# A change to a kernel

A Trainium2 kernel in Tile. Each change is traced through the code before it is run; then its result is given, and at the end why.

## The inputs

From the reference program:

~~~python
D_MODEL = 1024
BATCH = 1
SEQ = 128
DEPTH = 2
DEC_BATCH = 1
DEC_SEQ = 512
PAST_LEN = 128
GRID_W = 64
N_AB = (DEPTH + 1) // 2
N_CD = DEPTH // 2
N_MOD = 9
D_FF = 2816
NORM_EPS = 1e-6
SHORT_CONV = 3
A_HEAD = 64
A_HEADS = 8
A_WIDTH = A_HEADS * A_HEAD
A_DECAY_LORA = 64
A_ICLR_LORA = 64
A_GATE_LORA = 128
A_GN_EPS = 64e-5
A_SPLITS = (A_WIDTH, 2 * A_WIDTH, 3 * A_WIDTH, 3 * A_WIDTH + 2 * A_DECAY_LORA, 3 * A_WIDTH + 2 * A_DECAY_LORA + 2 * A_ICLR_LORA)
A_COLS = A_SPLITS[-1] + A_GATE_LORA
B_HEADS = 4
B_DK = 128
B_DV = 128
B_WIDTH = B_HEADS * B_DV
B_CHUNK = 64
B_COLS = 4 * B_WIDTH + 4 * B_HEADS
AB_COLS = A_COLS + B_COLS
C_HEADS = 8
C_Q_RANK = 384
C_KV_RANK = 256
C_NOPE = 64
C_ROPE = 32
C_V = 64
C_WIDTH = C_HEADS * C_V
C_COLS = C_Q_RANK + C_KV_RANK + C_ROPE
ROPE_BASE = 10000.0
Q_BLOCK = 128
D_WIDTH = 512
D_ORDER = 2
D_BANDS = 16
D_EMB = 1 + 2 * D_BANDS
D_FILTER_HIDDEN = 64
D_DECAY_TARGET = 1e-2
D_FAST_PCT = 0.3
D_SLOW_PCT = 1.5
~~~

The reference program's inputs, by name, type and shape:

~~~text
x_prompt: float32 [1, 128, 1024]
x_sample: float32 [1, 512, 1024]
state_rwkv: float32 [1, 1, 2, 8, 64, 64]
state_gdn: float32 [1, 1, 2, 4, 128, 128]
cache_ckv: float32 [1, 1, 128, 256]
cache_kpe: float32 [1, 1, 128, 32]
c: float32 [1, 1024]
c_ctx: float32 [1024]
w_mod: float32 [2, 1024, 9216]
b_mod: float32 [2, 9216]
norm_ffn1: float32 [2, 1024]
norm_mix: float32 [2, 1024]
norm_ffn2: float32 [2, 1024]
ffn1_w_gu: float32 [2, 1024, 5632]
ffn1_w_down: float32 [2, 2816, 1024]
ffn2_w_gu: float32 [2, 1024, 5632]
ffn2_w_down: float32 [2, 2816, 1024]
w_out: float32 [2, 1024, 1024]
ab_w_in: float32 [1, 1024, 3984]
rwkv_mu: float32 [1, 1920]
rwkv_w0: float32 [1, 2, 512]
rwkv_w_up: float32 [1, 2, 64, 512]
rwkv_a0: float32 [1, 2, 512]
rwkv_a_up: float32 [1, 2, 64, 512]
rwkv_g_up: float32 [1, 128, 512]
rwkv_k_k: float32 [1, 512]
rwkv_k_a: float32 [1, 512]
rwkv_r_k: float32 [1, 8, 64]
rwkv_ln_w: float32 [1, 512]
rwkv_ln_b: float32 [1, 512]
gdn_conv: float32 [1, 3, 1536]
gdn_a_log: float32 [1, 2, 4]
gdn_dt_bias: float32 [1, 2, 4]
gdn_norm: float32 [1, 128]
cd_w_in: float32 [1, 1024, 2208]
mla_q_norm: float32 [1, 384]
mla_w_uq: float32 [1, 384, 768]
mla_kv_norm: float32 [1, 256]
mla_w_ukv: float32 [1, 256, 1024]
hy_conv: float32 [1, 3, 1536]
hy_w1: float32 [1, 33, 64]
hy_b1: float32 [1, 64]
hy_w2: float32 [1, 64, 64]
hy_b2: float32 [1, 64]
hy_w3: float32 [1, 64, 2048]
hy_freq: float32 [1, 2, 64]
hy_bias: float32 [1, 2, 512]
final_norm: float32 [1024]
~~~

## The kernel

This version passes the check below. Parts that the changes do not touch are left out, as marked.

~~~python
import math
import numpy as np
import concourse.bass as bass
import concourse.tile as tile
from concourse import mybir
F32 = mybir.dt.float32
F32R = mybir.dt.float32r
AF = mybir.ActivationFunctionType
ALU = mybir.AluOpType
PSUM = bass.MemoryType.PSUM
DRAM = bass.MemoryType.DRAM
P = 128
# ... lines 13 to 16 left out
H = T // 2
KD = D // P
# ... lines 19 to 21 left out
NG = 5
# ... lines 23 to 26 left out
NSB = 7
# ... lines 28 to 30 left out
HID = ("hidh0", "hidl0", "hidh1", "hidl1")
# ... lines 32 to 34 left out
CH = 64
NCH = T // CH
# ... lines 37 to 90 left out
def _hyena_consts():
# ... lines 92 to 94 left out
    for L, order in ((LP, np.arange(LP)), (LS, _evenodd())):
# ... lines 96 to 98 left out
        lin = np.append(f(1e-4) * (f(1) - step) + f(15) * step, f(15)).astype(f)
        ang = f(2.0 * math.pi / L) * t[:, None] * lin
        feats.append(np.concatenate([tn[:, None], np.cos(ang), -np.sin(ang)], 1).astype(f)[order].T)
        lo, hi = math.log(1e-2) / 1.5, math.log(1e-2) / 0.3
        step = np.arange(511, dtype=f) / f(511)
        deltas = np.abs(np.append(f(lo) * (f(1) - step) + f(hi) * step, f(hi)).astype(f))
        win.append(np.exp(-tn[:, None] * deltas).astype(f)[order])
# ... lines 106 to 127 left out
def _pack(i):
# ... lines 129 to 166 left out
    gate = np.full(P, -1)
    for s in range(2):
        for d in range(2):
            for hh in range(4):
                gate[64 * s + 32 * d + hh] = base + 2048 + 8 * d + 4 * s + hh
    lst = [gate]
    for hh in range(4):
# ... lines 174 to 218 left out
class K:
    def __init__(self, tc, I, O):
        self.tc, self.nc, self.I, self.O = tc, tc.nc, I, O
# ... lines 222 to 236 left out
    def t(self, pool, shape, tag, dt=F32, bufs=None):
        bufs = self.bufs.setdefault((id(pool), tag), bufs)
        kw = {} if bufs is None else {"bufs": bufs}
        return pool.tile(shape, dt, tag=tag, name=self.name(tag), **kw)
    def mm(self, out, lhsT, rhs, start=True, stop=True):
        self.nc.tensor.matmul(out=out, lhsT=lhsT, rhs=rhs, start=start, stop=stop)
    def ps(self, tag="mm"):
        return self.psum.tile([P, 512], F32, tag=tag, name=self.name("ps"), bufs=self.tags[tag])
# ... lines 245 to 250 left out
    def mark(self, what):
        self.marks.append((self.n, what))
    def fetch(self):
        while self.bg and self.steps and len(self.fetched) < (self.mbufs + 1) // 4:
            self.steps -= 1
            key, load, use = self.bg.pop(0)
            self.fetched.append((key, load(), use))
# ... lines 258 to 265 left out
    def settle(self):
        if self.turn is not None:
# ... lines 268 to 304 left out
    def banks(self, **tags):
        if self.psum is not None:
# ... lines 307 to 310 left out
    def open_x(self, src):
        self.xp = self.pool(self.name("xp"), reuse_waits="tile")
        self.x = [self.t(self.xp, [P, KD, H], f"x{c}") for c in range(2)]
        if src is not None:
            self.load_x(src)
        self.np = self.pool(self.name("np"), bufs=2, reuse_waits="tile")
    def load_x(self, src, halves=(0, 1)):
        for c in halves:
# ... lines 319 to 328 left out
    def mod_items(self, l, j):
# ... lines 330 to 334 left out
        def load(k):
            def go():
                out = []
                for kk in (k, k + 1):
                    for c in range(0, D, 2 * W):
                        w = self.t(self.mp, [P, 2 * W], "wmod", bufs=self.mbufs)
                        nc.sync.dma_start(out=w, in_=self.I["wmod"][l, j, kk, :, c:c + 2 * W])
                        out.append(w)
# ... lines 343 to 355 left out
        def fin():
            r = self.t(self.np, [P, H], "nsq")[:, :W]
            nc.scalar.copy(out=r, in_=at["q"][:, :W])
# ... lines 359 to 379 left out
    def load_split(self, ap, k, m=P, to=None):
        nc = self.nc
        w = self.t(self.wp, [P, KD, P], "wr", bufs=NWR)[:, :k, :m]
        if to is None:
# ... lines 384 to 386 left out
        nc.scalar.copy(out=wh, in_=w)
        nc.vector.tensor_sub(out=wl, in0=w, in1=wh.bitcast(F32))
        return wh, wl
    def split(self, hi, lo, x):
        self.nc.scalar.copy(out=hi, in_=x)
        self.nc.vector.tensor_sub(out=lo, in0=x, in1=hi.bitcast(F32))
    def mm3(self, out, w, x, k, c0=0, n=H, order=None):
        last = 3 * k - 1
        i = 0
        for kk in order or range(k):
            for a, b in ((w[0], x[0]), (w[0], x[1]), (w[1], x[0])):
                self.mm(out, a[:, kk], b[:, kk, c0:c0 + n], start=i == 0, stop=i == last)
                i += 1
    def start_norm(self, l=None, j=None, gname=None, keep=False):
        if not keep:
            self.nacc, self.nr = [None, None], [None, None]
        if l is None:
# ... lines 404 to 416 left out
    def stat_end(self, c, tag="mm"):
# ... lines 418 to 421 left out
        nc.scalar.activation(out=r, in_=q[:, :H], func=AF.Sqrt, scale=1.0 / D, bias=self.eps)
        nc.vector.reciprocal(out=r, in_=r)
    def finish_norm(self, tag="mm", ks=range(KD), raw=None):
        if self.nr[1] is None:
# ... lines 426 to 428 left out
    def modulate(self, c, k, raw=None):
        nc = self.nc
        r = self.nr[c]
        if self.h is None:
            x = self.x[c]
            nc.vector.scalar_tensor_tensor(out=x[:, k], in0=x[:, k], scalar=self.col("fin", k), in1=r, op0=ALU.mult, op1=ALU.mult)
            if k % 2 == 1:
                nc.sync.dma_start(out=self.O["y"][c, :, k - 1:k + 1], in_=x[:, k - 1:k + 1])
            return
        xn = self.t(self.np, [P, H], "nx" if raw is None or k % 2 else "nsq", bufs=None if raw is not None and k % 2 == 0 else NX)
# ... lines 439 to 441 left out
        for cond, a, b in self.spans(c):
            A, B = self.nA[:, cond, k:k + 1], self.nB[:, cond, k:k + 1]
            nc.vector.scalar_tensor_tensor(out=xn[:, a:b], in0=self.x[c][:, k, a:b], scalar=A, in1=r[:, a:b], op0=ALU.mult, op1=ALU.mult)
            if raw:
                nc.scalar.activation(out=raw[k // (KD // 2)][:, k % (KD // 2), a:b], in_=xn[:, a:b], func=AF.Identity, bias=B)
                continue
            nc.scalar.activation(out=xn[:, a:b], in_=xn[:, a:b], func=AF.Identity, bias=B)
        if raw is None:
            nc.scalar.copy(out=hi, in_=xn)
            (nc.vector if c else nc.gpsimd).tensor_tensor(out=lo, in0=xn, in1=hi.bitcast(F32), op=ALU.subtract)
    def residual(self, q, c, d, gate):
        for cond, a, b in self.spans(c):
            self.nc.vector.scalar_tensor_tensor(out=self.x[c][:, d, a:b], in0=q[:, a:b], scalar=gate[:, cond, d:d + 1],
                                                in1=self.x[c][:, d, a:b], op0=ALU.mult, op1=ALU.add)
    def branch(self, weight, x, n, gate, nxt, keep, order=None):
# ... lines 457 to 462 left out
        if nk:
            room = [self.t(pool, [P, KD, H] if cols is None else cols, g, F32R) for g in tags]
            flat = [r.rearrange("p a b -> p (a b)") for r in room]
        for c in range(2):
# ... lines 467 to 469 left out
            for i, d in enumerate(ds):
# ... lines 471 to 479 left out
                self.residual(q, c, d, gate)
# ... lines 481 to 486 left out
        if self.h is None:
            self.finish_norm()
    def quarters(self, fp, room):
# ... lines 490 to 494 left out
        part = [self.t(fp, [P, K2, H], f"b{i}", F32R) for i in range(6)]
        for r, k in ((r0a, top), (r0b, bot)):
            nc.gpsimd.tensor_tensor(out=r, in0=hi0[:, k].bitcast(F32), in1=lo0[:, k].bitcast(F32), op=ALU.add)
        def split(to, r):
            hi = nc.scalar.copy(out=to[0], in_=r)
            lo = v.tensor_sub(out=to[1], in0=r, in1=to[0].bitcast(F32))
            return to, hi, lo
        B = {"11": (hi0[:, top], lo0[:, top]), "21": (hi0[:, bot], lo0[:, bot])}
        self.finish_norm(ks=range(K2), raw=(r1a, r1b))
        hi1, lo1 = self.h[1]
        after = lambda i: self.tc.issue_after(i.ins)
# ... lines 506 to 508 left out
        B["t1"], hi, lo = split(part[:2], r0a)
        with after(hi), after(lo):
# ... lines 511 to 513 left out
            B["t2"], hi, lo = split(part[2:4], r0a)
        with after(hi), after(lo):
            B["t3"], hi, lo = split(part[4:], r1a)
        with after(hi), after(lo):
            B["t4"], hi, lo = split((hi1[:, top], lo1[:, top]), r0b)
            B["22"], hi, lo = split((hi1[:, bot], lo1[:, bot]), r1b)
        return B
    def ffn(self, l, w, nxt):
# ... lines 522 to 525 left out
        gate = self.mods[l, 3 * j + 2]
# ... lines 527 to 538 left out
        def parts(*raws):
            wh, wl = (self.t(self.wp, [P, KD, P], g, F32R) for g in ("wh", "wl"))
            at = 0
            for r, eng in raws:
                n = r.shape[1]
                hi, lo = wh[:, at:at + n], wl[:, at:at + n]
                nc.scalar.copy(out=hi, in_=r)
# ... lines 546 to 553 left out
        def first(f):
# ... lines 555 to 557 left out
            nc.scalar.copy(out=p1, in_=q)
# ... lines 559 to 561 left out
        def strip(f, B, put):
            V, G = nc.vector, nc.gpsimd
            g, a11, a12 = load(f, 0)
            _, a21, a22 = load(f, 1)
            S = [self.t(fp, [P, n, P], f"S{i}") for i, n in enumerate((K2, KD, K2))]
            s1, s2, s3, s4 = S[0], S[1][:, :K2], S[1][:, K2:], S[2]
# ... lines 568 to 577 left out
            (s1, a22), (s2, s3), (s4,) = parts((s1, G), (a22, V)), parts((S[1], V)), parts((s4, G))
            u3, c = (self.t(self.np, [P, H], g, bufs=b) for g, b in (("nsq", None), ("nx", NX)))
            if f not in early:
                p1 = product(a11, B["11"])
                nc.scalar.copy(out=u, in_=p1)
                add(g0, product(a12, B["21"]), u)
            nc.scalar.activation(out=g0, in_=g0, func=AF.Silu)
            p5 = product(s1, B["t1"])
            add(u, product(s2, B["t2"]), u)
            add(u3, product(s3, B["t3"]), u)
            add(c, p5, u3)
            add(u, p5, u)
            add(u3, product(a22, B["t4"]), u3)
            V.tensor_mul(out=u3, in0=u3, in1=g0)
            put(0, u3)
            add(u, product(s4, B["22"]), u)
# ... lines 594 to 596 left out
        for gi, (fa, fb) in enumerate(FGROUPS):
            n = fb - fa
            if gi == 0:
                for f in range(NE):
                    first(f)
                    if f == 0:
                        B = self.quarters(fp, lambda: [self.t(fp, [P, NG, H], g) for g in HID])
            hid = [self.t(fp, [P, NG, H], g, F32R) for g in HID]
            hid = [hid[:2], hid[2:]]
            for f in range(fa, fb):
                strip(f, B, lambda c, s: self.split(hid[c][0][:, f - fa], hid[c][1][:, f - fa], s))
# ... lines 608 to 614 left out
            for d in range(KD):
                ww = self.load_split(wd[d, :, fa:fb], n)
                for c in range(2):
                    q = self.ps()
                    self.mm3(q[:, :H], ww, hid[c], n)
                    self.residual(q, c, d, gate)
# ... lines 621 to 625 left out
        self.branch(lambda d: wd[d, :, fa:fb], hid, n, gate, nxt, (self.hp, ("hh", "hl"), None, KD * H // (n * P)))
        self.flush()
        self.close(fp)
    def padded(self, q, pp):
        nc = self.nc
        nc.scalar.copy(out=pp[:, 1:1 + LP], in_=q[0][:, :LP])
        nc.scalar.copy(out=pp[:, 2 + LP:2 + H], in_=q[0][:, LP:H])
        nc.scalar.copy(out=pp[:, 2 + H:2 + T], in_=q[1][:, :H])
    def pads(self, pool, n):
        out = []
        for i in range(n):
# ... lines 637 to 639 left out
            out.append(pp)
# ... lines 641 to 657 left out
    def rsqrt_cols(self, pool, src, eps, tag="t", scale=1.0):
        nc = self.nc
        r = self.t(pool, [P, T], tag)
        for c in range(2):
            nc.scalar.activation(out=r[:, c * H:c * H + H], in_=src[c][:, :H], func=AF.Sqrt, scale=scale, bias=eps)
# ... lines 663 to 674 left out
    def spread(self, r, wide, tag):
        n = T // P
        self.nc.scalar.copy(out=wide.rearrange("p (c t) -> p c t", t=CH), in_=r.unsqueeze(2).broadcast_to([P, 2 * n, CH]))
        for a in range(0, n, 4):
# ... lines 679 to 682 left out
            yield slice(P * a, P * b), q[:, :P * (b - a)]
    def invert_blocks(self, eng, L, X, j0, tmp):
        n = 32
        np_, nj = X.shape[:2]
        for s in range(j0, n - 1):
# ... lines 688 to 690 left out
            eng.tensor_tensor(out=tm, in0=L[s // 16][:, s % 16, t].unsqueeze(1).broadcast_to([np_, a, b]),
                              in1=X[:, :a, s].unsqueeze(2).broadcast_to([np_, a, b]), op=ALU.mult)
            eng.tensor_tensor(out=X[:, :a, t], in0=X[:, :a, t], in1=tm, op=ALU.subtract)
# ... lines 694 to 699 left out
    def in_proj0(self, h, first):
# ... lines 701 to 710 left out
        def gate():
            q = self.strip(I["abg"][0], h)
            o = self.t(ip, [P, T], "o", bufs=2)
            for c in range(2):
                nc.scalar.copy(out=o[:, c * H:c * H + H], in_=q[c][:, :H])
# ... lines 716 to 730 left out
        def shift(i, mi, func=None):
            q = first[i] if i < 2 else self.strip(I["abr"][i], h)
# ... lines 733 to 737 left out
            for a, b, g in ((0, LP, 0), (LP, T, 1)):
                nc.scalar.activation(out=o[:, a:b], in_=p[:, a + 1 + g:b + 1 + g], func=AF.Copy, scale=omu[:, mi:mi + 1])
                nc.vector.scalar_tensor_tensor(out=o[:, a:b], in0=nb[:, a + g:b + g], scalar=hmu[:, mi:mi + 1],
                                               in1=o[:, a:b], op0=ALU.mult, op1=ALU.add)
            if func is not None:
# ... lines 743 to 753 left out
        gate()
# ... lines 755 to 760 left out
    def conv3(self, p, w, out):
        nc = self.nc
        for a, b, g in ((0, LP, 0), (LP, T, 1)):
            o = out[:, a:b]
            a, b = a + g, b + g
            nc.scalar.activation(out=o, in_=p[:, a + 1:b + 1], func=AF.Copy, scale=w[1])
            nc.vector.scalar_tensor_tensor(out=o, in0=p[:, a:b], scalar=w[0], in1=o, op0=ALU.mult, op1=ALU.add)
            nc.vector.scalar_tensor_tensor(out=o, in0=p[:, a + 2:b + 2], scalar=w[2], in1=o, op0=ALU.mult, op1=ALU.add)
    def mixers0(self, h):
        nc, I = self.nc, self.I
        self.banks(mm=4, ma=3, mt=1)
        self.mark("in0")
        first = self.early([I["abr"][0], I["abr"][1]], h, "mt")
# ... lines 774 to 776 left out
        rest = self.in_proj0(h, first)
# ... lines 778 to 809 left out
        self.banks(ma=2, mt=1, mj=1, mc=2, mg=2)
# ... lines 811 to 814 left out
        for i in range(NZ):
            z = self.t(self.rt, [P, 2, 2, P], f"Z{i}"), self.t(self.rt, [P, 2, P], f"B{i}")
            for a in z:
                nc.gpsimd.memset(a, 0.0)
            self.zeroed.append(z)
        self.halves, self.zi2 = [[[self.t(self.rt, [P, P], f"h{i}{j}{k}") for k in range(3)] for j in range(2)] for i in range(2)], 0
        for a in [a for i in self.halves for j in i for a in j]:
            nc.gpsimd.memset(a, 0.0)
        self.tc.swap_default_side()
        sets.append(self.pool("set2", bufs=1, reuse_waits="tile"))
        self.tc.swap_default_side()
        run = {}
        def advance(now, n):
# ... lines 828 to 831 left out
            while left:
                for i in list(left):
                    self.mark(f"C{i}")
                    r = next(run[i], False)
                    if r is not None:
                        left[i] -= 1
                        if r is False or not left[i]:
# ... lines 839 to 872 left out
    def rwkv_prep(self, hp, xp):
# ... lines 874 to 883 left out
        nc.scalar.activation(out=sq, in_=k, func=AF.Square, scale=kc)
# ... lines 885 to 898 left out
        L = self.t(xp, [P, 2 * NCH, CH], "L")
        eG = self.t(xp, [P, 2, NCH], "eG")
        sa = []
        for d in range(2):
# ... lines 903 to 909 left out
            sa.append((sig, a))
        PQ, ks = [], []
        for d in range(2):
            pt, qt = sa[d]
            rd = (lambda x: ch(x)) if d == 0 else (lambda x: ch(x)[:, :, ::-1])
            G = self.w()
            nc.vector.tensor_tensor_scan(out=G, data0=self.reset, data1=pt, initial=0.0, op0=ALU.mult, op1=ALU.add)
            nc.gpsimd.tensor_tensor(out=pt, in0=G, in1=pt, op=ALU.subtract)
            nc.scalar.activation(out=pt, in_=pt, func=AF.Exp, scale=-KAPPA)
# ... lines 919 to 921 left out
            nc.scalar.activation(out=rt, in_=G, func=AF.Exp, scale=-KAPPA)
# ... lines 923 to 925 left out
            nc.scalar.activation(out=G, in_=G, func=AF.Exp, scale=KAPPA)
            kd = self.t(ra, [P, T], "kd", bufs=2)
            nc.scalar.activation(out=kd, in_=qt, func=AF.Identity, scale=self.col("k_a", hp), bias=self.oka[:, hp:hp + 1])
# ... lines 929 to 932 left out
            PQ.append((ch(pt), ch(qt)))
            ks.append((kd, G))
# ... lines 935 to 939 left out
        def late():
# ... lines 941 to 943 left out
            for c0 in range(0, NCH, n):
                qs = [self.ps("ma"), self.ps("ma")]
                for i in range(n):
                    for d in range(2):
                        for hh, q in enumerate(qs):
                            hr = slice(64 * hh, 64 * hh + 64)
                            self.mm(q[64 * d:64 * d + 64, CH * i:CH * i + CH], PQ[d][1][hr, c0 + i], PQ[d][0][hr, c0 + i])
                for hh, q in enumerate(qs):
                    g = NCH * hh + c0
# ... lines 953 to 963 left out
    def inverses(self, R, G):
        nc, ra = self.nc, self.ar
        NP = NCH // 2
        RL, LT = R["L"], G["LT"]
# ... lines 968 to 974 left out
        for b in range(2):
            for u in range(2):
                nc.sync.dma_start(out=rv(dr[0])[b, u], in_=RL[quad(1 - u, b), :, cb(b)])
                for e in range(2):
                    nc.sync.dma_start(out=gv(dr[0], e)[b, u], in_=LT[quad(u, b), e, :, cb(b)])
        iv = lambda shape: self.t(ra, shape, "iv", bufs=4)
        L = [iv([nb, 16, 32]) for _ in range(2)]
# ... lines 982 to 990 left out
        for j0, nj, eng in ((0, NPOOL, nc.gpsimd), (NPOOL, 32 - NPOOL, nc.vector)):
            X = self.t(ra, [nb, nj, 32], f"X{j0}")
            flat = X.rearrange("p a b -> p (a b)")
            nc.gpsimd.memset(flat, 0.0)
            nc.gpsimd.memset(flat[:, j0::33], 1.0)
            self.invert_blocks(eng, L, X, j0, self.t(ra, [nb, 192], "inv", bufs=2))
            nc.sync.dma_start(out=dr[1][:, j0:j0 + nj], in_=X)
            xs.append((X, j0, eng))
        for i in range(2):
            xt = iv([nb, 16, 32])
            for X, j0, eng in xs:
                eng.tensor_copy(out=xt[:, :, j0:j0 + X.shape[1]], in_=X.rearrange("p s t -> p t s")[:, 16 * i:16 * i + 16])
            nc.sync.dma_start(out=dr[2][:, 16 * i:16 * i + 16], in_=xt)
        yield
        rn = iv([P, 2 * NCH, 32])
        gn = self.t(ra, [P, NP, 32], "gn")
        for b in range(2):
            for u in range(2):
                nc.sync.dma_start(out=RL[quad(1 - u, b), :, cb(b)], in_=rv(dr[1])[b, u])
                for e in range(2):
                    nc.sync.dma_start(out=LT[quad(u, b), e, :, cb(b)], in_=gv(dr[2 - e], e)[b, u])
# ... lines 1012 to 1018 left out
        for d in range(2):
# ... lines 1020 to 1023 left out
            for u in range(2):
                hi = quad(u, 1)
                nc.scalar.activation(out=zr[hi, NCH * d:NCH * d + NCH], in_=qv(qr[d], hi, NCH), func=AF.Copy, scale=-1.0)
        for c in range(NP):
            for e in range(2):
                for z in range(2):
                    lo, hi = quad(z, 1 - e), quad(z, e)
                    self.mm(qv(qg, hi, NP)[:, c], LT[lo, e, c, cb(e)], gn[lo, c])
        nc.scalar.activation(out=zg, in_=qv(qg, slice(None), NP), func=AF.Copy, scale=-1.0)
# ... lines 1033 to 1040 left out
        for c in range(NP):
            for e in range(2):
                for z in range(2):
                    lo, hi = quad(z, 1 - e), quad(z, e)
                    self.mm(qv(qg, lo, NP, 32 * NP)[:, c], zg[hi, c], LT[hi, e, c, cb(e)])
        for e in range(2):
            for z in range(2):
                lo = quad(z, 1 - e)
                nc.vector.tensor_copy(out=LT[lo, e, :, cb(e)], in_=qv(qg, lo, NP, 32 * NP))
        yield
    def chunks(self, i, R, G, ys):
        nc, I, rt = self.nc, self.I, self.rt
        S = [None, self.t(rt, [P, 2, CH], "S", bufs=NSB)]
        nc.sync.dma_start(out=S[1], in_=I["srw"][:, i].rearrange("d p v -> p d v"))
# ... lines 1055 to 1058 left out
        G["O"] = self.t(G["gp"], [P, NCH // 2, P], "O")
        for s in range(NCH - PCH):
            sets = [[(W, 1, self.gdn_step(G, PCH + s, NCH - 1 - s, W[1], s < (NCH - PCH) // 2)),
                     (S, 1, self.rwkv_step(R, y, PCH + s, NCH - 1 - s, S[1], s < (NCH - PCH) // 2))]]
            if s < PCH:
                sets.append([(W, 0, self.gdn_step(G, s, PCH - 1 - s, W[0], s < PCH // 2)),
                             (S, 0, self.rwkv_step(R, y, s, PCH - 1 - s, S[0], s < PCH // 2))])
            for runs in sets:
                while runs:
                    for run in list(runs):
                        to, j, steps = run
                        r = next(steps, False)
                        if r is False:
                            runs.remove(run)
                        elif r is not None:
                            to[j] = r
                    yield
            if s == PCH - 1:
                nc.sync.dma_start(out=self.O["s_rwkv"][:, i].rearrange("d p v -> p d v"), in_=S[0])
                for d in range(2):
                    nc.sync.dma_start(out=self.O["s_gdn"][d, i], in_=W[0][d])
            yield True
    def rwkv_step(self, X, ys, c0, c1, S, first):
        nc, rt = self.nc, self.rt
        ZD, XD, XT, eG = [X[n] for n in ("ZD", "XD", "L", "eG")]
        ident = self.con("ident")
        pair = slice(c0, NCH + c1 + 1, NCH + c1 - c0)
        hrs = [slice(64 * hh, 64 * hh + 64) for hh in range(2)]
        dc = [(0, c0), (1, c1)]
        XV = self.t(rt, [P, 2, P + CH], "XV", bufs=NXV)
        nc.sync.dma_start(out=XV, in_=XD[:, pair])
        XS, VS = XV[:, :, :P], XV[:, :, P:]
        Z, B = self.zeroed[self.zi % len(self.zeroed)]
        self.zi += 1
        for hh, hr in enumerate(hrs):
            nc.sync.dma_start(out=Z[hr, :, hh], in_=ZD[hr, pair])
        at, _ = CONST["rmask"]
        mask = self.const[:, at:at + P].unsqueeze(1).broadcast_to([P, 4, P])
        AT = self.t(rt, [P, 2, 2, P], "AT", bufs=3)
        q = self.ps("mj")
        for d, c in dc:
            self.mm(q[:, 2 * P * d:2 * P * d + 2 * P], XS[:, d], Z[:, d].rearrange("p h t -> p (h t)"))
        nc.vector.tensor_tensor(out=AT.rearrange("p d h t -> p (d h) t"), in0=q.rearrange("p (e t) -> p e t", e=4), in1=mask, op=ALU.mult)
        E = self.t(rt, [P, 2, P], "E", bufs=3)
        q = self.ps("mj")
        for d, c in dc:
            nc.tensor.transpose(out=q[:, P * d:P * d + P], in_=XS[:, d], identity=ident)
        nc.scalar.copy(out=E, in_=q[:, :2 * P].rearrange("p (d m) -> p d m", d=2))
        VU = self.t(rt, [P, 2, P], "VU", bufs=3)
        rows = [(d, c, hrs[d], hrs[1 - d]) for d, c in dc]
        for d, hr in enumerate(hrs):
            self.mm(q[hr, 2 * P:3 * P], VS[:, d], ident)
        for d, c, r, u in rows:
            nc.scalar.copy(out=VU[r, d], in_=q[r, 2 * P:3 * P])
# ... lines 1113 to 1124 stand in the diff
        q = self.ps("mc")
        for hh, hr, d, c, r, u in turns:
            self.mm(q[u, hr], XT[:, NCH * hh + c], B[:, d, hr])
        for d, c, r, u in rows:
            nc.scalar.activation(out=VU[u, d], in_=q[u, :P], func=AF.Copy, scale=-1.0)
        S2 = self.t(rt, [P, 2, CH], "S", bufs=NSB)
        for d, c in dc:
            yield
            q = self.ps("mc")
            for hr in hrs:
                self.mm(q[hr, :CH], E[:, d, hr], VU[:, d, hr])
            e = eG[:, d, c:c + 1]
            if S is None:
                nc.vector.tensor_scalar(out=S2[:, d], in0=q[:, :CH], scalar1=e, scalar2=None, op0=ALU.mult)
            else:
                Se = self.t(rt, [P, CH], "Se", bufs=4)
                nc.scalar.activation(out=Se, in_=S[:, d], func=AF.Copy, scale=e)
                nc.vector.scalar_tensor_tensor(out=S2[:, d], in0=q[:, :CH], scalar=e, in1=Se, op0=ALU.mult, op1=ALU.add)
        yield
        q = self.ps("mc")
        for d, c in dc:
            outs = [(q[hr, CH * d:CH * d + CH], hh, hr) for hh, hr in enumerate(hrs)]
            if S is not None:
                for o, hh, hr in outs:
                    self.mm(o, S[:, d], Z[:, d, hh, CH:], stop=False)
            for o, hh, hr in outs:
                self.mm(o, VU[:, d, hr], AT[:, d, hh, CH:], start=S is None)
        for d, c in dc:
            to, x = ys[:, CH * c:CH * c + CH], q[:, CH * d:CH * d + CH]
            x = x if d == 0 else x[:, ::-1]
            if first:
                nc.scalar.copy(out=to, in_=x)
            else:
                nc.vector.tensor_tensor(out=to, in0=to, in1=x, op=ALU.add)
        yield S2
    def rwkv_tail(self, hp, ys, X):
# ... lines 1161 to 1169 left out
        nc.scalar.activation(out=n2, in_=self.head_sums(sq, "mt"), func=AF.Sqrt, scale=1.0 / CH, bias=self.geps)
# ... lines 1171 to 1173 left out
        nc.scalar.activation(out=ys, in_=ys, func=AF.Identity, scale=self.col("ln_w", hp), bias=self.col("ln_b", hp))
        b2 = self.t(self.rt, [P, T], "tt", bufs=3)
        nc.sync.dma_start(out=b2, in_=X["b2"])
# ... lines 1177 to 1186 left out
    def gdn_gates(self):
        nc, gp = self.nc, self.ar
        NP = NCH // 2
# ... lines 1190 to 1199 left out
        nc.scalar.activation(out=sp, in_=sp, func=AF.Exp, scale=-1.0)
# ... lines 1201 to 1209 left out
        T_ = lambda n, k=8: self.t(gp, [P, NP, k], n)
# ... lines 1211 to 1223 left out
        eGl = self.t(gp, [P, 8, NCH], "eGl")
# ... lines 1225 to 1228 left out
        nc.sync.dma_start(out=eGl, in_=gl.rearrange("d h c -> (d h) c").unsqueeze(0).broadcast_to([P, 8, NCH]))
        eG, ko, nG, sG = T_("eGt"), T_("ko"), T_("nG"), T_("sG")
        for z in range(2):
            rr = slice(64 * z, 64 * z + 64)
            for d in range(2):
                nc.vector.tensor_tensor(out=ko[rr, :, 4 * d:4 * d + 4], in0=eGl[rr, 4 * d:4 * d + 4, z::2].rearrange("p h c -> p c h"),
                                        in1=gt[rr, :, 4 * d:4 * d + 4], op=ALU.subtract)
        nc.scalar.activation(out=ko, in_=ko, func=AF.Exp)
        nc.scalar.activation(out=eGl, in_=eGl, func=AF.Exp)
        nc.scalar.activation(out=eG, in_=gt, func=AF.Exp)
        nc.vector.tensor_scalar(out=nG, in0=eG, scalar1=-1.0, scalar2=None, op0=ALU.mult)
        for z in range(2):
            nc.vector.tensor_copy(out=sG[64 - 64 * z:128 - 64 * z], in_=eG[64 * z:64 * z + 64])
        bS, kS = [self.t(gp, [P, NCH, 4], n) for n in ("bS", "kS")]
        self.by_step(bS, bt[:, :, 0:4], bt[:, :, 4:8])
        self.by_step(kS, ko[:, :, 0:4], ko[:, :, 4:8])
        self.gate = dict(gt=gt, bt=bt, eGl=eGl, nG=nG, sG=sG, bS=bS, kS=kS)
    def by_step(self, out, fw, bw):
        nc = self.nc
        NP = NCH // 2
# ... lines 1249 to 1253 left out
    def gdn_prep(self, hh, gp):
        nc, ra, gate = self.nc, self.ar, self.gate
        ident, ones = self.con("ident"), self.con("ones")
        NP = NCH // 2
        KQ = self.t(gp, [P, NCH, 2, CH], "KQ")
        v, k = self.gw(), self.gw()
        src = lambda j: self.pd[16 + 4 * hh + j]
        for z in range(2):
            for j in range(2):
                nc.sync.dma_start(out=KQ[:, z::2, z if j else 1 - z], in_=src(j).rearrange("p (c z t) -> z p c t", z=2, t=CH)[z])
# ... lines 1264 to 1266 left out
        Vt, Kt = self.t(gp, [P, NP, P], "Vt"), self.t(gp, [P, NP, P], "Kt")
        turn = lambda q, i, x: nc.tensor.transpose(out=q[:, P * i:P * i + P], in_=x, identity=ident)
        flat = KQ.rearrange("p c a t -> p (c a t)")
        for g, m in ((0, 4), (4, 1)):
            for j in range(2):
# ... lines 1272 to 1275 left out
                if j:
                    nc.scalar.copy(out=Kt[:, g:g + m], in_=q[:, :m * P].rearrange("p (c m) -> p c m", c=m))
# ... lines 1278 to 1284 left out
        nc.scalar.activation(out=rq0, in_=rs[:, :NP], func=AF.Sqrt, scale=1.0 / P)
# ... lines 1286 to 1289 left out
        bS, kS = self.t(gp, [P, NCH], "bSh"), self.t(gp, [P, NCH], "kSh")
        for d in range(2):
            nc.gpsimd.tensor_tensor(out=bk[:, 1 - d], in0=gate["bt"][:, :, 4 * d + hh], in1=rk, op=ALU.mult)
        rS = self.t(gp, [P, NCH], "rS")
        self.by_step(rS, rk, rk)
        nc.gpsimd.tensor_tensor(out=bS, in0=rS, in1=gate["bS"][:, :, hh], op=ALU.mult)
        nc.gpsimd.tensor_tensor(out=kS, in0=bS, in1=gate["kS"][:, :, hh], op=ALU.mult)
        for g, m in ((0, 4), (4, 1)):
# ... lines 1298 to 1301 left out
            nc.vector.tensor_tensor(out=Vt[:, g:g + m], in0=qv, in1=nk[:, g:g + m].unsqueeze(2).broadcast_to([P, m, P]), op=ALU.mult)
# ... lines 1303 to 1306 left out
        for g, m in ((0, 4), (4, 1)):
            q = self.ps("mt")
            for i in range(2 * m):
                z = i % 2
                rhs = KQ[:, 2 * g + i] if z == 0 else KQ[:, 2 * g + i, ::-1]
                self.mm(q[64 * z:64 * z + 64, P * (i // 2):P * (i // 2) + P], KQ[:, 2 * g + i, z], rhs)
            qv = q[:, :m * P].rearrange("p (c j t) -> p c j t", c=m, j=2)
            nc.vector.tensor_tensor(out=kk[:, g:g + m], in0=qv[:, :, 0], in1=offd.broadcast_to([P, m, CH]), op=ALU.mult)
            nc.scalar.copy(out=kq[:, g:g + m], in_=qv[:, :, 1])
        Gb = self.gw([P, 2, NP, CH])
        for z in range(2):
            for d in range(2):
                nc.sync.dma_start(out=Gb[64 * z:64 * z + 64, 1 - d], in_=self.gd[d, hh, :, z].unsqueeze(0).broadcast_to([64, NP, CH]))
        at, _ = CONST["gneg"]
        gm = self.gw([P, 2, NP, CH])
        for d in range(2):
            for c in range(NP):
                nc.vector.scalar_tensor_tensor(out=gm[:, 1 - d, c], in0=Gb[:, 1 - d, c], scalar=gate["gt"][:, c, 4 * d + hh:4 * d + hh + 1],
                                               in1=self.const[:, at + CH * d:at + CH * d + CH], op0=ALU.subtract, op1=ALU.min)
        nc.scalar.activation(out=gm, in_=gm, func=AF.Exp)
        AQ, LT = self.t(gp, [P, 2, NP, CH], "AQ"), self.t(gp, [P, 2, NP, CH], "LT")
        kb = self.gw([P, 2, NP, CH])
        b2 = lambda x: x.unsqueeze(1).broadcast_to([P, 2, NP, CH])
        for e in range(2):
            nc.gpsimd.tensor_tensor(out=kb[:, e], in0=kk, in1=bk[:, e].unsqueeze(2).broadcast_to([P, NP, CH]), op=ALU.mult)
        nc.vector.tensor_tensor(out=LT, in0=kb, in1=gm, op=ALU.mult)
        nc.vector.tensor_tensor(out=AQ, in0=gm, in1=b2(kq), op=ALU.mult)
        return dict(KQ=KQ, Vt=Vt, Kt=Kt, AQ=AQ, LT=LT, gp=gp, rq=rq, bS=bS, kS=kS, hh=hh)
    def gdn_step(self, X, c0, c1, S, first):
        nc, rt, gate = self.nc, self.rt, self.gate
        KQ, Vt, Kt, AQ, LT, O = [X[n] for n in ("KQ", "Vt", "Kt", "AQ", "LT", "O")]
        hh = X["hh"]
        half = lambda z: slice(64 * z, 64 * z + 64)
        dcs = [(d, c, c // 2, half(c % 2), half(1 - c % 2), 4 * d + hh) for d, c in ((0, c0), (1, c1))]
        have = S[0] is not None
# ... lines 1342 to 1389 stand in the diff
        NP = NCH // 2
        o, rq = X["O"], X["rq"]
        sq = self.t(self.rt, [P, NP, P], "tt", bufs=3)
        ss = self.t(self.rt, [P, NP], "gss", bufs=2)
        for c in range(NP):
            nc.scalar.activation(out=sq[:, c], in_=o[:, c], func=AF.Square, accum_out=ss[:, c:c + 1])
        for _ in range(2):
            nc.gpsimd.tensor_tensor(out=ss, in0=ss, in1=rq, op=ALU.mult)
        nc.scalar.activation(out=ss, in_=ss, func=AF.Sqrt, scale=1.0 / P, bias=self.eps)
        nc.vector.reciprocal(out=ss, in_=ss)
        nc.gpsimd.tensor_tensor(out=ss, in0=ss, in1=rq, op=ALU.mult)
        nc.vector.tensor_tensor(out=o, in0=o, in1=ss.unsqueeze(2).broadcast_to([P, NP, P]), op=ALU.mult)
        z = self.t(self.rt, [P, T], "tt", bufs=3)
        nc.sync.dma_start(out=z, in_=self.pd[19 + 4 * hh])
        for g, m in ((0, 4), (4, 1)):
            q = self.ps("mt")
            for i in range(m):
                nc.tensor.transpose(out=q[:, P * i:P * i + P], in_=o[:, g + i], identity=self.con("ident"))
            qv = q[:, :m * P].rearrange("p (c z t) -> p c z t", c=m, z=2)
            zv = z[:, P * g:P * g + P * m].rearrange("p (c z t) -> p c z t", c=m, z=2)
            for par in range(2):
                nc.vector.scalar_tensor_tensor(out=zv[:, :, par], in0=qv[:, :, 1 - par], scalar=self.col("gnorm"),
                                               in1=zv[:, :, par], op0=ALU.mult, op1=ALU.mult)
        (nc.gpsimd if hh == 3 else nc.sync).dma_start(out=self.mixd[4 + hh], in_=z)
    def small_split(self, pool, ap, k):
        w = self.t(pool, [P, 3, P], "wr")[:, :k]
        out = [self.t(pool, [P, 3, P], g, F32R, bufs=2)[:, :k] for g in ("wh", "wl")]
        self.nc.sync.dma_start(out=w, in_=ap)
        self.split(*out, w)
        return out
    def latents(self, h, first):
        nc, I = self.nc, self.I
# ... lines 1422 to 1429 left out
        def latent(strips, n, gname, put):
            xs = []
            acc = self.t(ap, [P, T], "acc", bufs=2)
            for j in range(n):
                q = first[j] if strips else self.strip(I["cdm"][j], h)
# ... lines 1435 to 1443 left out
                xs.append(x)
            rn = self.rsqrt_cols(ap, self.both(ones, acc), self.eps, scale=1.0 / (P * n))
# ... lines 1446 to 1454 left out
        nc.sync.dma_start(out=self.O["ckv"].rearrange("k p t -> p k t"), in_=ckv[:, :, :LP])
# ... lines 1456 to 1459 left out
        nc.scalar.copy(out=kpe, in_=q[0][:32, :LP])
        nc.sync.dma_start(out=self.O["kpe"], in_=kpe)
# ... lines 1462 to 1472 left out
        for kt in range(TK // P):
# ... lines 1474 to 1480 left out
            nc.scalar.copy(out=V[:, kt], in_=q)
        self.close(ap)
    def heads(self, ap):
# ... lines 1484 to 1487 left out
        scale = 96.0 ** -0.5
        kt, qt, om, PT, S = {}, {}, {}, {}, {}
        def project(hh):
            if hh % 2 == 0:
# ... lines 1492 to 1495 left out
                for c in range(2):
                    q = self.ps()
                    self.mm3(q[:, :TK // 2], wk, (ch, cl), 2, c * (TK // 2), TK // 2)
                    for e in range(2):
                        nc.scalar.copy(out=kt[hh + e][:64, c * (TK // 2):(c + 1) * (TK // 2)], in_=q[64 * e:64 * e + 64, :TK // 2])
# ... lines 1501 to 1503 left out
            for c in range(2):
# ... lines 1505 to 1507 left out
                nc.scalar.copy(out=o[:64, cs], in_=q[:64, :H])
# ... lines 1509 to 1511 left out
        def softmax(hh, qi):
# ... lines 1513 to 1517 left out
            for i, (k0, n) in enumerate(keys):
                self.mm(ss[i][:, :n], qt[hh][:96, P * qi:P * qi + P], kt[hh][:96, k0:k0 + n])
                nc.vector.tensor_reduce(out=mx[:, i:i + 1], in_=ss[i][:, :n], axis=mybir.AxisListType.X, op=ALU.max)
            if len(keys) > 1:
                nc.vector.tensor_tensor(out=mx[:, :1], in0=mx[:, :1], in1=mx[:, 1:], op=ALU.max)
            nc.vector.tensor_scalar(out=mx[:, :1], in0=mx[:, :1], scalar1=-scale, scalar2=None, op0=ALU.mult)
            pr = S[hh, qi] = self.t(ap, [P, 2 * H], "pr", bufs=2)
            for i, (k0, n) in enumerate(keys):
                nc.scalar.activation(out=pr[:, i * H:i * H + n], in_=ss[i][:, :n], func=AF.Exp, scale=scale, bias=mx[:, :1],
# ... lines 1527 to 1531 left out
        def values(hh, qi):
            e = hh % 2
            rows = slice(64 * e, 64 * e + 64)
            pr = S.pop((hh, qi))
            if qi == 0:
# ... lines 1537 to 1542 left out
                nc.scalar.copy(out=pt, in_=q[:, :P])
                q = self.ps("tr")
                self.mm(q[rows, :P], V[:, 0, 64 * hh:64 * hh + 64], pt)
                nc.scalar.copy(out=om[hh // 2][rows, :P], in_=q[rows, :P])
# ... lines 1547 to 1553 left out
            if qi == 4 and e == 1:
# ... lines 1555 to 1558 left out
                nc.scalar.copy(out=om[hh // 2][:, P:], in_=q)
# ... lines 1560 to 1563 left out
        for i, (hh, qi) in enumerate(units):
# ... lines 1565 to 1569 left out
            if qi == 4:
                yield
    def filters(self):
# ... lines 1573 to 1590 left out
        for i in range(2):
# ... lines 1592 to 1609 left out
            if i == 0:
                yield
                load2("hw3")
                load("win")
        yield
# ... lines 1615 to 1617 left out
        for o in range(2):
# ... lines 1619 to 1622 left out
            for ts in ((0, 3), (1, 4), (2,)):
# ... lines 1624 to 1628 left out
                for t in ts:
                    for d in range(2):
                        nc.vector.tensor_tensor(out=hpm[d][:, t], in0=q[t, d], in1=W["win"][:, t], op=ALU.mult)
                    if t < 2:
# ... lines 1633 to 1635 left out
                        nc.scalar.copy(out=b, in_=a)
                yield
            bias = hb[:, o]
            for cs in range(2):
# ... lines 1640 to 1644 left out
                else:
                    nc.scalar.copy(out=g, in_=q)
                nc.sync.dma_start(out=self.hd[o, 0, cs], in_=g)
                for j in range(2):
# ... lines 1649 to 1655 left out
                    else:
                        nc.scalar.copy(out=e, in_=qe)
# ... lines 1658 to 1665 left out
                    yield
        self.close(fp)
    def hyena_in(self, h, pool):
# ... lines 1669 to 1673 left out
        for i in range(12):
# ... lines 1675 to 1680 left out
            else:
                dst = (zt, xt)[i // 4]
                for g, n in ((0, 4), (4, 1)):
# ... lines 1684 to 1692 left out
                    nc.scalar.copy(out=dst[:, g:g + n, P * (i % 4):P * (i % 4) + P], in_=q[:, :P * n].rearrange("p (t c) -> p t c", t=n))
            yield
    def hyena(self, hp):
# ... lines 1696 to 1713 left out
        def filt(o, g):
            out = []
            for cs in range(2):
                t = B_("H", 4)
                nc.sync.dma_start(out=t, in_=self.hd[o, g, cs])
                out.append(t)
            return out
        for o in range(2):
# ... lines 1722 to 1725 left out
            yield
            Y = []
            for j in range(2):
                EO = {}
                for cs in range(2):
# ... lines 1731 to 1735 left out
                    nc.scalar.copy(out=e, in_=qe)
# ... lines 1737 to 1750 left out
                Y.append(r)
                yield
# ... lines 1753 to 1788 left out
    def dump(self, name):
        if name in self.O:
            for c in range(2):
                self.nc.sync.dma_start(out=self.O[name][c], in_=self.x[c])
    def mods_now(self, l, js, beside=(), x=None):
# ... lines 1794 to 1798 left out
        for i, j in enumerate(js):
# ... lines 1800 to 1805 left out
            if x is not None:
# ... lines 1807 to 1813 left out
    def out_proj(self, l, nxt):
# ... lines 1815 to 1818 left out
        for c in range(2):
# ... lines 1820 to 1825 left out
            mix.append((hi, lo))
# ... lines 1827 to 1832 left out
        self.banks(mm=4, mx=4)
# ... lines 1834 to 1839 left out
        self.banks(mm=8)
# ... lines 1841 to 1856 left out
    def mixers1(self, h):
        self.banks(mm=4, mx=4)
        self.mark("mla")
        first = self.early([self.I["cdm"][3], self.I["cdm"][4]], h, "mx")
        self.l1 = self.pool("l1", bufs=1, reuse_waits="tile")
        self.latents(h, first)
        self.banks(mm=2, sc=4, tr=2)
# ... lines 1864 to 1904 left out
def kernel(**inputs):
# ... lines 1906 to 1909 left out
    I, O = {}, {}
    for n, a in arrays.items():
        I[n] = nc.dram_tensor(f"in_{n}_dram", a.shape, mybir.dt.from_np(a.dtype), kind="ExternalInput").ap()
    for n, shape in OUTS.items():
        O[n] = nc.dram_tensor(f"out_{n}_dram", shape, F32, kind="ExternalOutput").ap()
    with tile.TileContext(nc, schedule_with_timeline_sim=True) as tc:
        K(tc, I, O).run()
    r = _run(nc, [{f"in_{n}_dram": a for n, a in arrays.items()}], core_ids=[0])
    return _unpack({n: r.results[0][f"out_{n}_dram"] for n in OUTS})
~~~

## The check

Each version is built for the chip and then run in the instruction-level simulator with its race detector on. The run must end, and the outputs must be finite and agree with the reference within bounds. A version can fail by a data race, a semaphore race, a deadlock, NaN or inf, wrong values, a read of memory that it has not written, or a refusal by the build. The simulator fills memory that was never written with NaN and refuses most reads of bytes that still belong to an earlier tile. Tile gives a tile its slot at its first write; tiles of one tag take their slots in the order in which the code first writes them, while other ready work may be reordered; a deadlock over slots is found when the kernel is built. The race detector takes semaphore waits and drains, with what follows from them, as order. Queue order serves between TensorE's matmuls and transposes, except in the row-tile case below; on another engine it does not order a compute instruction's write after an earlier compute instruction's read, whatever the distance. It also counts as data races, when nothing orders them, two engines on one PSUM bank and 32-partition quadrant, reads included; two matmuls from different row tiles of one tiling mode into one bank and quadrant; and two Pool instructions in which different Q7 cores both read or both write the same 16 partitions, the cores being counted from each operand's start partition. A wait on an engine's compute instruction covers its earlier compute instructions. Most reads of SBUF or PSUM bytes last written under another tensor's name are refused, padding included.

## Change 1, to the kernel above

~~~diff
--- before.py
+++ after.py
@@ -1113,12 +1113,14 @@
         yield
         q = self.ps("mc")
         turns = [(hh, hr) + row for hh, hr in enumerate(hrs) for row in rows]
-        for a in range(0, 4, 2):
-            for hh, hr, d, c, r, u in turns[a:a + 2]:
-                self.mm(q[r, hr], AT[r, d, hh, :CH], VU[r, d, hr], stop=S is None)
-            if S is not None:
-                for hh, hr, d, c, r, u in turns[a:a + 2]:
-                    self.mm(q[r, hr], Z[:, d, hh, :CH], S[:, d], start=False)
+        alone = S is None
+        state = lambda hh, first: [self.mm(q[r, hr], Z[:, d, h, :CH], S[:, d], start=first, stop=not first)
+                                   for h, hr, d, c, r, u in turns if h == hh]
+        within = lambda hh, first: [self.mm(q[r, hr], AT[r, d, h, :CH], VU[r, d, hr], start=first or alone, stop=not first or alone)
+                                    for h, hr, d, c, r, u in turns if h == hh]
+        for part, hh, first in ((state, 0, True), (within, 0, False), (within, 1, True), (state, 1, False)):
+            if part is within or not alone:
+                part(hh, first)
         for d, c, r, u in rows:
             (nc.vector.tensor_copy, nc.scalar.copy)[d](out=B[r, d], in_=q[r, :P])
         yield
@@ -1342,48 +1344,54 @@
         self.zi2 += 1
         mine = self.halves[self.zi2 % 2]
         halves = lambda c: mine[c % 2]
+        q = self.ps("mg")
+        qd = [q[:, :P], q[:, P:2 * P]]
+        qx = q[:, 2 * P:3 * P]
         if have:
             for d, c, cp, r, o, dh in dcs:
                 yield
-                qd = self.ps("mg")[:, :P]
-                self.mm(qd, KQ[:, c].rearrange("p a t -> p (a t)"), S[d])
-                B = halves(c)[0]
-                nc.vector.scalar_tensor_tensor(out=B[r], in0=qd[r], scalar=gate["nG"][r, cp, dh:dh + 1], in1=Vt[r, cp], op0=ALU.mult, op1=ALU.add)
+                self.mm(qd[d], KQ[:, c].rearrange("p a t -> p (a t)"), S[d])
+                nc.vector.scalar_tensor_tensor(out=halves(c)[0][r], in0=qd[d][r], scalar=gate["nG"][r, cp, dh:dh + 1], in1=Vt[r, cp],
+                                               op0=ALU.mult, op1=ALU.add)
+        yield
+        for d, c, cp, r, o, dh in dcs:
+            if have:
+                self.mm(qx[r], LT[:, 1 - d, cp], halves(c)[0])
+            else:
+                self.mm(qx[r], LT[r, 1 - d, cp], Vt[r, cp])
+        for d, c, cp, r, o, dh in dcs:
+            if d == 0:
+                nc.vector.tensor_scalar(out=halves(c)[2][r], in0=qx[r], scalar1=X["kS"][r, c0:c0 + 1], scalar2=None, op0=ALU.mult)
+            else:
+                nc.scalar.activation(out=halves(c)[2][r], in_=qx[r], func=AF.Copy, scale=X["kS"][r, c0:c0 + 1])
+        for d, c, cp, r, o, dh in dcs:
+            nc.scalar.activation(out=halves(c)[1][r], in_=qx[r], func=AF.Copy, scale=X["bS"][r, c0:c0 + 1])
+        if have:
+            for d, c, cp, r, o, dh in dcs:
                 if first:
-                    nc.scalar.activation(out=O[o, cp], in_=qd[o], func=AF.Copy, scale=gate["sG"][o, cp, dh:dh + 1])
+                    nc.scalar.activation(out=O[o, cp], in_=qd[d][o], func=AF.Copy, scale=gate["sG"][o, cp, dh:dh + 1])
                 else:
-                    nc.vector.scalar_tensor_tensor(out=O[o, cp], in0=qd[o], scalar=gate["sG"][o, cp, dh:dh + 1], in1=O[o, cp],
+                    nc.vector.scalar_tensor_tensor(out=O[o, cp], in0=qd[d][o], scalar=gate["sG"][o, cp, dh:dh + 1], in1=O[o, cp],
                                                    op0=ALU.mult, op1=ALU.add)
         yield
         q = self.ps("mg")
-        for d, c, cp, r, o, dh in dcs:
-            if have:
-                self.mm(q[r, :P], LT[:, 1 - d, cp], halves(c)[0])
-            else:
-                self.mm(q[r, :P], LT[r, 1 - d, cp], Vt[r, cp])
-        for d, c, cp, r, o, dh in dcs:
-            if d == 0:
-                nc.vector.tensor_scalar(out=halves(c)[2][r], in0=q[r, :P], scalar1=X["kS"][r, c0:c0 + 1], scalar2=None, op0=ALU.mult)
-            else:
-                nc.scalar.activation(out=halves(c)[2][r], in_=q[r, :P], func=AF.Copy, scale=X["kS"][r, c0:c0 + 1])
-        for d, c, cp, r, o, dh in dcs:
-            nc.scalar.activation(out=halves(c)[1][r], in_=q[r, :P], func=AF.Copy, scale=X["bS"][r, c0:c0 + 1])
         out = []
         for d, c, cp, r, o, dh in dcs:
-            yield
-            q = self.ps("mg")
-            self.mm(q[:, :P], Kt[:, cp], halves(c)[2])
+            self.mm(q[:, P * d:P * d + P], Kt[:, cp], halves(c)[2])
             S2 = self.t(rt, [P, P], "W", bufs=12)
             if have:
-                nc.vector.scalar_tensor_tensor(out=S2, in0=S[d], scalar=gate["eGl"][:, dh, c:c + 1], in1=q[:, :P], op0=ALU.mult, op1=ALU.add)
+                nc.vector.scalar_tensor_tensor(out=S2, in0=S[d], scalar=gate["eGl"][:, dh, c:c + 1], in1=q[:, P * d:P * d + P], op0=ALU.mult, op1=ALU.add)
             else:
-                nc.vector.tensor_copy(out=S2, in_=q[:, :P])
-            self.mm(q[o, P:2 * P], AQ[:, 1 - d, cp], halves(c)[1])
+                nc.vector.tensor_copy(out=S2, in_=q[:, P * d:P * d + P])
+            out.append(S2)
+        yield
+        for d, c, cp, r, o, dh in dcs:
+            self.mm(q[o, 2 * P:3 * P], AQ[:, 1 - d, cp], halves(c)[1])
+        for d, c, cp, r, o, dh in dcs:
             if first and not have:
-                nc.scalar.copy(out=O[o, cp], in_=q[o, P:2 * P])
+                nc.scalar.copy(out=O[o, cp], in_=q[o, 2 * P:3 * P])
             else:
-                nc.vector.tensor_tensor(out=O[o, cp], in0=O[o, cp], in1=q[o, P:2 * P], op=ALU.add)
-            out.append(S2)
+                nc.vector.tensor_tensor(out=O[o, cp], in0=O[o, cp], in1=q[o, 2 * P:3 * P], op=ALU.add)
         yield out
     def gdn_tail(self, hh, X):
         nc = self.nc
~~~

### Trace

1. The diff, hunk by hunk.
 - `rwkv_step`, the `q = self.ps("mc")` block: the loop over `turns` in pairs becomes the lambdas `state` and `within`, driven by `for part, hh, first in (...)`. It touches one `mc` bank, `AT`, `VU`, `Z` and `S`, and binds the names `alone`, `state`, `within`, `part`, `hh` and `first`.
 - `gdn_step`, first half: one `mg` tile now holds `qd[0]` (columns 0:128), `qd[1]` (128:256) and `qx` (256:384). The O writes move after the `qx` evacuation.
 - `gdn_step`, second half: one `mg` tile holds both state updates (columns 0:256) and the output product (256:384), with a `yield` between them.

2. PSUM flags in the new `rwkv_step` loop, with state. The order is state hh=0 (start), within hh=0 (accumulate and stop), within hh=1 (start), state hh=1 (accumulate and stop). For d=0 the output is `q[0:64, hr]`, and for d=1 it is `q[64:128, hr]`, so the two d groups lie in different quadrants. Can the start for hh=1 destroy hh=0? The Trainium skill's page on PSUM states that `first_mm` clears the written bits of the bank in the quadrants written, not the data. Both hh=0 groups are complete by then, so nothing later accumulates on cleared bits. This closes.

3. Flags without state (`alone` true). `within` gives `start=first or alone` = True and `stop=not first or alone` = True for both hh. `state` is skipped by `if part is within or not alone`. Four single matmuls result, on disjoint outputs. The lambdas' own parameter `first` and comprehension name `h` do not leak.

4. Row tiles. `within` d=0 uses partitions 0:64 of `AT` and writes 0:64; d=1 uses 64:128 and writes 64:128. `state` contracts over 128 partitions. The two row tiles of the 64-row mode never write one quadrant, so no row-tile collision arises here.

5. Names bound by the loop. `for part, hh, first in (...)` is a plain statement in the body of the generator `rwkv_step`, not in a comprehension. Its targets are therefore locals of the function, whose signature is `def rwkv_step(self, X, ys, c0, c1, S, first)`. Does the loop overwrite the parameter? It does: the last tuple is `(state, 1, False)`, so after the loop `first` is False and `hh` is 1, even when `part` is not called.

6. Later uses of those names. `hh` is rebound by `for hh, hr, d, c, r, u in turns` and by the `outs` comprehension, which is harmless. `first` is read near the end of the generator: `if first: nc.scalar.copy(out=to, in_=x)`, else `nc.vector.tensor_tensor(out=to, in0=to, in1=x, op=ALU.add)`. No line in between restores it. The copy branch is now unreachable.

7. Running `chunks`. The first call, at s=0, is `rwkv_step(R, y, 2, 9, S[1], 0 < 4)`, passing True. It should copy into columns 64·2..191 and 64·9..639 of `y`. After the loop it instead adds: `to = ys[:, 128:192]` is read as `in0`.
 - Middle trip s=3: c0=5, c1=6, also passed True, and it also adds into unwritten columns.
 - Trips s=4 to 7 (c0=6..9, c1=5..2) are second visits and were meant to add.
 - Short sequence s=0: c0=0, c1=1, True passed, False used.
 So every chunk's first visit reads `y` before anything has been written there.

8. Does some line initialise `y`? Its creation is in lines 1055 to 1058, left out. The printed code carries the `first` argument solely to choose between a copy and an add, and the printed lines of `rwkv_step` hold the only writes to `ys` before `rwkv_tail`. A memset there would make that branch pointless, and none is shown. The bytes are then either NaN fill or, since the mixers run after the norms and input projections have cycled through SBUF pools, another tile's leftovers, which the simulator refuses to read. The suspicion stands.

9. `gdn_step`, sharing a bank. `qd[0]` is written with start over 128 partitions, VectorE reads `qd[0][r]`, then TensorE writes `qd[1]` in the same tile. Tile tracks same-bank pairs of two engines and serialises them. The starts for `qd[1]` and `qx` clear bits only, so `qd[d][o]` is still intact when O reads it later. With c0=2+s and c1=9-s the parities always differ, so `qx[r]` covers both halves and the two outputs are disjoint. This closes.

10. `gdn_step` does not rebind `first`: its loops use `d, c, cp, r, o, dh` only. O at first visit is written by the `have` branch (`nc.scalar.activation(out=O[o, cp]...)`) or by the copy under `first and not have`. The contrast with step 7 is that O still gets its initial write.

11. Slots of `mg`. `self.banks(ma=2, mt=1, mj=1, mc=2, mg=2)` gives two. In one step with state the first tile's last reads, the O lines, are emitted before the second `self.ps("mg")`, so in code order each stepping generator is done with one tile before it uses the next. How many heads run at once is in left-out lines; no cycle follows from the printed ones.

12. Weighing. The gdn rewrite and the accumulation flags hold. The certain fault is the overwritten `first`, met on every schedule at the first output addition of `rwkv_step`: an add reads `y` columns that no instruction wrote. The forecast is a refused read of unwritten or foreign bytes.

Verdict before the run: it reads memory that it has not written, or goes out of bounds (chance of passing: 3 in 100).

### Result

The version read memory that it had not written, or went out of bounds.

~~~text
RuntimeError: Attempt to read data for sbuf tensor ys_1593_9364 (id: 1151) accessed memory that's potentially conflicting with
  - hl_1163_6059 (line 240, 
~~~

## Trying a fix

Steps 5 to 8 found it: `ys_1593_9364` is the `ys` that the add reads as `in0`, and `hl_1163_6059`, made at line 240 in `t`, is the earlier tile whose leftovers step 8 expected. The message is cut there. The repair must keep the parameter `first` intact.

~~~diff
--- before.py
+++ after.py
@@ -1119,7 +1119,7 @@
         within = lambda hh, first: [self.mm(q[r, hr], AT[r, d, h, :CH], VU[r, d, hr], start=first or alone, stop=not first or alone)
                                     for h, hr, d, c, r, u in turns if h == hh]
-        for part, hh, first in ((state, 0, True), (within, 0, False), (within, 1, True), (state, 1, False)):
+        for part, head, begin in ((state, 0, True), (within, 0, False), (within, 1, True), (state, 1, False)):
             if part is within or not alone:
-                part(hh, first)
+                part(head, begin)
         for d, c, r, u in rows:
             (nc.vector.tensor_copy, nc.scalar.copy)[d](out=B[r, d], in_=q[r, :P])
~~~

With `head` and `begin` as loop targets, `first` keeps the caller's value, so a chunk's first visit copies into `ys` and its second visit adds. Matmul order and flags stay the same, and no tile is added. What remains is a fault that the early stop hid, such as wrong values or a race in the `mg` bank that `gdn_step` now shares; steps 9 and 11 make that unlikely, and the build already accepted the slots. Chance of passing: 91 in 100.

The patched version passed the check.

The run confirms the repair in the check, though the patched version was not run on a chip. It cures the fault: each first visit copies into `ys` again, and the new matmul order and the shared `mg` tiles stay, with no order added and nothing given up. Renaming the parameter `first` and its reader would have served as well. Steps 9 and 11 were checked only as part of the whole run, not alone.

## Why change 1 failed

The deciding rule is Python's scoping, seen in the code: a plain `for` statement assigns its targets in the enclosing function, even where the body skips the call. With it goes the check's stated refusal to read bytes that still belong to an earlier tile. Before the change, the loop targets `a` and `hh, hr, d, c, r, u` left the parameter alone.

A chip would be harmed: by the code, the add folds leftover data, or whatever lies there, into the output of each first visit (not run).

The trace in hindsight. Steps 5 to 7 decided it, and their numbers recount correctly, trips s=3 to 7 included.

Step 6 is false in one phrase: `hh` is "rebound ... by the `outs` comprehension". The comprehension has its own scope; the loops `for o, hh, hr in outs` rebind it. The finding is unaffected.

Step 7's T and PCH and step 8's missing memset rested on left-out lines. The message settles the doubt in step 8: the bytes still belonged to an earlier tile, so no write to `ys` had covered them. The pass of the patched version leaves no fault standing in the bank sharing and slot questions of steps 9 and 11 as far as the check reaches.

To carry over. When a loop is rewritten inside a long function, compare each loop target with the function's parameters and other local names, and follow every later read of a name that is shared. Here a flag that chose between the first copy and a later add was lost.
